# A change to a kernel

A Trainium2 kernel in raw Bass. Each change is traced through the code before it is run; then its result is given, and at the end why.

## The inputs

From the reference program:

~~~python
D_MODEL = 1024
BATCH = 1
SEQ = 256
DEPTH = 2
CHUNK = 64
EPS = 1e-6
POOL_WINDOWS = (2, 4, 8, 16)
POOL_GROUP = D_MODEL // 4
POOL_WIDTH = 4 * POOL_GROUP
SGU_LEN = 128
SGU_HEAD_DIM = 128
SGU_WIDTH = D_MODEL
SGU_HEADS = SGU_WIDTH // SGU_HEAD_DIM
GLA_HEADS = 4
GLA_KW = D_MODEL // 2
GLA_VW = D_MODEL
GLA_DK = GLA_KW // GLA_HEADS
GLA_DV = GLA_VW // GLA_HEADS
GLA_RANK = 16
GLA_TAU = 16.0
SB_HEAD_DIM = 128
SB_WIDTH = D_MODEL
SB_HEADS = SB_WIDTH // SB_HEAD_DIM
SB_QBLOCK = 128
EVEN_SIZES = (POOL_WIDTH, SGU_WIDTH, SGU_WIDTH, POOL_WIDTH + SGU_WIDTH)
ODD_SIZES = (GLA_KW, GLA_KW, GLA_VW, GLA_RANK, SB_WIDTH, SB_WIDTH, SB_WIDTH, GLA_VW + SB_WIDTH)
EVEN_IN = sum(EVEN_SIZES)
ODD_IN = sum(ODD_SIZES)
EVEN_MIX = POOL_WIDTH + SGU_WIDTH
ODD_MIX = GLA_VW + SB_WIDTH
N_EVEN = (DEPTH + 1) // 2
N_ODD = DEPTH // 2
DEPTH_2 = 1
MIX_WIDTH = D_MODEL
D_CONV = MIX_WIDTH // 2
D_SSM = MIX_WIDTH - D_CONV
CONV_HEAD_DIM = 64
CONV_HEADS = D_CONV // CONV_HEAD_DIM
def setup_inputs(seed=0):
    out = dict(first_inputs(seed))
    for name, value in second_inputs(seed + 1).items():
        if name != "x":
            out[name + "_2"] = value
    return out
def setup_inputs(seed=0):
    import zlib
    import numpy as np
    out = dict(_drawn_inputs(seed))
    spreads = {}
    factors = {'pool_scale': 4.191,
     'sgu_norm_g': 8.0,
     'sgu_b': 3.499,
     'gla_gate_b': 8.0,
     'gla_norm_g': 8.0,
     'ffn1_norm_2': 7.069,
     'lambda_re_2': 64.0,
     'lambda_im_2': 22.832,
     'log_dt_2': 26.8,
     'ssm_b_re_2': 32.608,
     'ssm_b_im_2': 33.008,
     'ssm_c_re_2': 34.808,
     'ssm_c_im_2': 32.248,
     'glu_b_2': 28.426,
     'out_norm_conv_2': 27.477,
     'out_norm_ssm_2': 24.925,
     'ffn2_norm_2': 8.0}
    for name, (base, spread) in spreads.items():
        noise = np.random.default_rng([zlib.crc32(name.encode()), seed]).standard_normal(out[name].shape)
        drawn = base * np.exp(spread * noise) if base else spread * noise
        out[name] = __import__('jax').numpy.asarray(drawn.astype(out[name].dtype))
    for name, factor in factors.items():
        out[name] = (out[name] * factor).astype(out[name].dtype)
    return out
~~~

## The kernel

This version passes the check below. Parts that the changes do not touch are left out, as marked.

~~~python
from contextlib import ExitStack
import numpy as np
import concourse.bass as bass
from concourse import mybir
F32 = mybir.dt.float32
F32R = mybir.dt.float32r
U32 = mybir.dt.uint32
I32 = mybir.dt.int32
ALU = mybir.AluOpType
ACT = mybir.ActivationFunctionType
MUL, ADD, SUB, MAX, MIN = ALU.mult, ALU.add, ALU.subtract, ALU.max, ALU.min
P = 128
T = 256
D = 1024
EPS = 1e-6
TWO_PI = 6.283185307179586
TP_HI = 6.28125
TP_LO = TWO_PI - TP_HI
MAGIC = 12582912.0
GELU_C = 2.0 * 0.7978845608028654
RING = 10
NH, NL = 4, 4
AHEAD_H, AHEAD_L = 3, 2
WORDS = 20496
RSQRT_MAGIC = 1595932665.0
R_C0, R_C1 = 0.703952253, 2.38924456
R_Q1, R_Q2 = 10.0 / (3.0 * R_C0 ** 2), 5.0 / R_C0 ** 4
R_S = 1.0 / (R_C0 * 0.375 * R_C0 ** 4) ** 2
C_ID, C_ONE, C_NU, C_NONE, C_IC, C_T, C_M2, C_K = 0, 128, 256, 384, 512, 640, 896, 898
C_I32 = 902
C_ALL = 934
def constants():
    c = np.zeros((P, C_ALL), np.float32)
    i = np.arange(P)
    c[:, C_ID:C_ID + P] = np.eye(P)
    c[:, C_ONE:C_ONE + P] = 1.0
    c[:, C_NU:C_NU + P] = np.where(i[:, None] >= i[None, :], -1.0, 0.0)
    c[:, C_NONE:C_NONE + P] = -1.0
    t = np.arange(16)
    ic = np.stack([1.0 / np.minimum(t + 1, w) for w in (2, 2, 4, 4, 8, 8, 16, 16)])
    c[:, C_IC:C_IC + 128] = ic.reshape(1, 128)
    c[:, C_T:C_T + T] = np.arange(T)
    c[:, C_I32:C_I32 + 32] = np.eye(P)[:, :32] + np.eye(P)[:, 32:64] + np.eye(P)[:, 64:96] + np.eye(P)[:, 96:]
    c[:, C_K] = 1.0
    c[:, C_K + 1] = np.pi / 2
    c[:, C_K + 2] = 0.0
    c[:, C_K + 3] = 0.0
    return c
EORD = (4, 5, 6, 7, 0, 1, 2, 3)
ADA_PE = (1, 3, 6, 9, 12)
class Eng:
    def __init__(self, e, steps):
        self.e, self.steps, self.n, self.seen = e, steps, 0, {}
    def wait_ge(self, sem, value):
        if value > self.seen.get(sem.name, 0):
            self.seen[sem.name] = value
            self.e.wait_ge(sem, value)
    def step(self, ins):
        ins.then_inc(self.steps, 1)
        self.n += 1
        return self.steps, self.n
class Side:
    def __init__(self):
        self.gens, self.due, self.rate = [], 0, 3
    def run(self, n):
        self.due += n
        while self.due >= 1 and self.gens:
            if next(self.gens[0], "end") == "end":
                self.gens.pop(0)
            else:
                self.due -= 1
        if not self.gens:
            self.due = 0
    def flush(self):
        while self.gens:
            self.run(1)
def idle(n):
    for _ in range(n):
        yield
def unit_list(I):
    units = []
    def cols(name, W, c0, n=256, k=8):
        units.append((name, W[0:k * P, c0:c0 + n].rearrange("(k p) n -> p k n", p=P), k, n))
    def half_k(name, W, r0, c0):
        units.append((name, W[r0:r0 + 512, c0:c0 + 512].rearrange("(k p) n -> p k n", p=P), 4, 512))
    def rows(name, W, r0):
        units.append((name, W[r0:r0 + 256, :].rearrange("(k p) n -> p k n", p=P), 2, 1024))
    def pair(name, Wa, Wb, r0, c0):
        units.append((name, [W[r0:r0 + 512, c0:c0 + 256].rearrange("(k p) n -> p k n", p=P) for W in (Wa, Wb)], 4, 512))
    def ada(W, n0, n1):
        return [("ada", W[256 * r:256 * r + 256, 1024 * cc:1024 * cc + 1024].rearrange("(k p) n -> p k n", p=P),
                 2, 1024) for cc in range(n0, n1) for r in range(4)]
    def weave(side, from_, clear=0):
        main = units[from_:]
        del units[from_:]
        k = 0
        for i, u in enumerate(main):
            while k < len(side) and (2 * k + 1) * (len(main) - clear) <= 2 * i * len(side):
                units.append(side[k])
                k += 1
            units.append(u)
        units.extend(side[k:])
    def ffn(tag, Wg, Wu, Wd):
        for b in range(12):
            if b < 11:
                pair(f"{tag}g{b}", Wg, Wu, 0, 256 * b)
                pair(f"{tag}u{b}", Wg, Wu, 512, 256 * b)
            if b > 0:
                rows(f"{tag}d{b - 1}", Wd, 256 * (b - 1))
    ew, ow, wi = I["even_in_w"][0], I["odd_in_w"][0], I["w_in_2"][0]
    a0, a1, a2 = I["ada_w"][0], I["ada_w"][1], I["w_mod_2"][0]
    units += ada(a0, 1, 2) + ada(a0, 0, 1)
    at = len(units)
    for j in range(4):
        half_k(f"v{j}", ew, 512 * (j % 2), 2048 + 512 * (j // 2))
    for j in range(4):
        cols(f"a{j}", ew, 256 * j)
    for j in range(4):
        cols(f"u{j}", ew, 1024 + 256 * j)
    for j in EORD:
        if j == 0:
            units.append(("pool", I["pool_w"][0].rearrange("g (k p) n -> p (g k) n", p=P), 8, 256))
        cols(f"eg{j}", ew, 3072 + 256 * j)
    for i, j in enumerate(EORD):
        rows(f"eo{i}", I["even_out_w"][0], 256 * j)
    weave(ada(a0, 2, 3) + ada(a1, 0, 2), at, 3)
    at = len(units)
    for j in range(4):
        cols(f"qk{j}", ow, 256 * j)
    for j in range(4):
        half_k(f"gv{j}", ow, 512 * (j % 2), 1024 + 512 * (j // 2))
    for j in range(8):
        cols(f"og{j}", ow, 5136 + 256 * j)
    for j in range(4):
        half_k(f"sv{j}", ow, 512 * (j % 2), 4112 + 512 * (j // 2))
    for j in range(4):
        cols(f"sq{j}", ow, 2064 + 256 * j)
        cols(f"sk{j}", ow, 3088 + 256 * j)
    for j in range(8):
        rows(f"oo{j}", I["odd_out_w"][0], 256 * j)
    weave(ada(a1, 2, 3) + ada(a2, 0, 4), at, 3)
    at = len(units)
    ffn("f1", I["ffn1_w_gate_2"][0], I["ffn1_w_up_2"][0], I["ffn1_w_down_2"][0])
    weave(ada(a2, 4, 8), at, 3)
    for name, c0 in (("wu0", 1536), ("wu1", 1792), ("wc0", 512), ("wv0", 1024), ("wb0", 0), ("wc1", 768),
                     ("wv1", 1280), ("wb1", 256)):
        cols(name, wi, c0)
    cols("glu", I["glu_w_2"][0], 0, 512, 4)
    for j in range(4):
        rows(f"wo{j}", I["w_out_2"][0], 256 * j)
    at = len(units)
    ffn("f2", I["ffn2_w_gate_2"][0], I["ffn2_w_up_2"][0], I["ffn2_w_down_2"][0])
    weave(ada(a2, 8, 9), at)
    return units
def ada_places(units, tails):
    at = {}
    summed, added = [], []
    def add(key):
        while added:
            at.setdefault(key, []).append(("add", added.pop(0)))
    def total(key):
        while summed:
            c = summed.pop(0)[0]
            at.setdefault(key, []).append(("sum", c))
            added.append(c)
    def half(key, m):
        if m % 8 == 0:
            total(key)
            add(key)
        at.setdefault(key, []).append(("half", m))
        if m % 8 == 7:
            summed.append([m // 8, False])
    for key, ms in (("p0", (0, 2, 4)), ("p1", (5, 7)), ("p2", (8, 10)), ("p3", (11,)), ("p4", (13, 14, 15))):
        for m in ms:
            at.setdefault(key, []).append(("half", m))
    m, held = 0, []
    for nm, *_ in units:
        if nm == "ada":
            m += 2
            if m > 16:
                held += [m - 2, m - 1]
        else:
            add(nm)
            if summed and summed[0][1]:
                total(nm)
            for c in summed:
                c[1] = True
            for x in held:
                half(nm, x)
            held = []
            if nm in tails:
                key = "tail " + nm
                total(key)
                add(key)
    return at
def build(nc, I, out):
    ctx = ExitStack()
    with ctx:
        def sb(name, shape, dt=F32):
            return ctx.enter_context(nc.sbuf_tensor(name, shape, dt))
        def sem(name):
            return ctx.enter_context(nc.semaphore(name))
        ring = sb("ring", [P, RING, 1024])
        WH = sb("WH", [P, NH, 1024], F32R)
        WL = sb("WL", [P, NL, 1024], F32R)
        hh = sb("hh", [P, 8, T], F32R)
        hl = sb("hl", [P, 8, T], F32R)
        YH = sb("YH", [P, 3, 2, T], F32R)
        YL = sb("YL", [P, 3, 2, T], F32R)
        GRH = sb("GRH", [P, 8, 16], F32R)
        GRL = sb("GRL", [P, 8, 16], F32R)
        GRW = sb("GRW", [P, 8, 16])
        xT = sb("xT", [P, 8, T])
        SQT = sb("SQT", [P, 8, T])
        RS = sb("RS", [P, 64])
        RR = sb("RR", [P, 16])
        cst = sb("cst", [P, C_ALL])
        VC = sb("VC", [P, 300])
        MOD = sb("MOD", [P, 24 + 24 + 72])
        PC = sb("PC", [P, 64])
        ACC = sb("ACC", [P, 1024])
        AR = sb("AR", [P, WORDS])
        pacc = ctx.enter_context(nc.psum_tensor("pacc", [P, 8, T], F32))
        pw = [ctx.enter_context(nc.psum_tensor(f"pw{i}", [P, 512], F32)) for i in range(4)]
        def ar(off, n):
            return AR[:, off:off + n]
        def v3(ap, a):
            return ap.rearrange("p (a n) -> p a n", a=a)
        def f2(ap):
            return ap.rearrange("p a n -> p (a n)")
# ... lines 231 to 249 left out
        VR = v3(AR[:, 0:4 * P], 4)
# ... lines 251 to 257 left out
        def col(name, i=0, n=1):
            return VC[:, rows[name] + i:rows[name] + i + n]
        def pack_loads(dma_start, a, s):
            r = 0
            for name, src, n in packs[a]:
                flat = src
                while len(flat.shape) > 1:
                    names = " ".join("abcd"[:len(flat.shape)])
                    flat = flat.rearrange(f"{names} -> ({names})")
                dma_start(VR[r:r + n, a, :], flat.rearrange("(r n) -> r n", n=P)).then_inc(s, 16)
                r += n
# ... lines 269 to 273 left out
        NPIECE = 2 * len(main)
        def ada_done(m):
            n = sum(x <= m for x in ADA_PE)
            return (s_adp, n) if m in ADA_PE else (s_ada, m + 1 - n)
        def slot(g):
            return ring[:, g % RING, :]
        s_ring = [sem(f"s_ring{i}") for i in range(RING)]
        def loads(g):
            src = units[g // 2][1]
            return len(src) if type(src) is list else 1
        def landed(g):
            return s_ring[g % RING], 16 * sum(loads(x) for x in range(g % RING, g + 1, RING))
        def half_of(n):
            return 2 * main[n // 2] + n % 2
# ... lines 288 to 359 left out
        def used(name, half=1):
            return s_use, 2 * index[name] + half + 1
        XN = AR[:, 512:512 + 2048].rearrange("p (a n) -> p a n", a=2)
        XR = AR[:, 8192:8192 + 2048].rearrange("p (a n) -> p a n", a=2)
        E_SWR, E_SWT, E_BB = 17792, 16768, 18816
        GLW = [AR[32 * q:32 * q + 16, 19840:20096] for q in range(2)]
        swT, swR, bB = v3(ar(E_SWT, 1024), 8), v3(ar(E_SWR, 1024), 8), ar(E_BB, 1024)
        DTR = AR[0:16, 2560:2688]
        M0, M1, M2 = MOD[:, 0:24], MOD[:, 24:48], MOD[:, 48:120]
        SIL, sil_e = PC[:, 16:32], PC[:, 32:48]
        DTC, GS, EBL, HG, NGB = PC[:, 0:16], PC[:, 48:56], PC[:, 32:48], PC[:, 32:40], PC[:, 40:44]
# ... lines 371 to 373 left out
        GT = v3(ar(0, 4096), 16)
        VV, UU = v3(ar(4096, 2048), 2), v3(ar(6144, 2048), 8)
        AP_, S1, S2 = v3(ar(8192, 2176), 8), v3(ar(10368, 2176), 8), v3(ar(12544, 2176), 8)
        YP = v3(ar(14720, 2048), 8)
        TMP = [ar(17792, 512), ar(18304, 512)]
        GV, SV_ = v3(ar(4096, 2048), 2), v3(ar(10240, 2048), 2)
        SQ_, SK_ = v3(ar(6144, 2048), 8), v3(ar(8192, 2048), 8)
        GQ, GK = ar(12288, 1024), ar(13312, 1024)
        T0, T1, T2, T3, T4, T5 = (ar(14336 + 1024 * i, 1024) for i in range(6))
        GLT = [AR[32 * q:32 * q + 16, 4096:4352] for q in range(2)]
        BC = T1.rearrange("p (c n) -> p c n", n=64)
        AT = T5.rearrange("p (b h t) -> p b h t", b=2, h=4)
        KT = v3(T4[:, 0:512], 4)
        ST = v3(GK, 4)
        KE, QS = (x.rearrange("p (h n) -> p h n", h=4)[:, :, 0:P] for x in (T1, T0))
        EBH = EBL.rearrange("p (h c) -> p h c", c=4)
        YC = v3(ar(16384, 2048), 8)
        SBE = [ar(18432 + 768 * i, 384) for i in range(2)]
        SBP = [ar(18432 + 768 * i + 384, 384) for i in range(2)]
        COS, SIN, MK = (v3(ar(2048 + 1024 * i, 1024), 16) for i in range(3))
        BIN = [[v3(ar(5120 + 2048 * h + 1024 * i, 1024), 8) for i in range(2)] for h in range(2)]
        CL = [v3(ar(9216 + 2560 * i, 2560), 16) for i in range(2)]
        SM = [v3(ar(9216 + 2560 * i, 2048), 16) for i in range(2)]
        CM = [ar(4096 + 512 * i, 512) for i in range(2)]
        TOEP = v3(ar(14336, 2048), 16)
        BK = [v3(ar(16384 + 512 * i, 512), 16) for i in range(2)]
        BR = [v3(ar(14336 + 256 * i, 256), 16) for i in range(2)]
        CR = [v3(ar(14848 + 256 * i, 256), 4) for i in range(2)]
        BU = [v3(ar(15360 + 256 * i, 256), 16) for i in range(2)]
        CU = [v3(ar(15872 + 256 * i, 256), 16) for i in range(2)]
        XP = [ar(17408 + 1280 * i, 1280) for i in range(2)]
        DREP = ar(20128, 16)
        LC = v3(ar(20160, 16 * 12), 12)
        PW = [v3(ar(19968 + 80 * i, 80), 5) for i in range(2)]
        TX, TK = v3(ar(4096, 1024), 16), v3(ar(2048, 1024), 16)
        PS = [[ar(512 * i, 512) for i in range(4)], [ar(5120 + 512 * i, 512) for i in range(4)]]
        SH = [[v3(ar(7168 + 1024 * h + 512 * i, 512), 8) for i in range(2)] for h in range(2)]
        SY = [PS[h][2] for h in range(2)]
        UR, ZP = v3(ar(16384, 1024), 16), v3(ar(17408, 1032), 4)
        BG = [v3(ACC[:, 512 * i:512 * i + 512], 2) for i in range(2)]
        YCV, YS = v3(ar(18440, 1024), 4), v3(ar(19464, 1024), 4)
        OUT, FX = v3(ar(4096, 2048), 2), v3(ar(6144, 2048), 8)
        LA_, TH, _, SN, CN, LT1, LT2, LT3, CFR, CFI, LX1, LX2 = (LC[:, i, :] for i in range(12))
        XNW = ar(512 * 3, T)
        def fbuf(blk, m):
            return ar(512 * (blk % 4) + T * m, T)
# ... lines 420 to 428 left out
        def y_free(i):
            return y_user[i - 3] if i >= 3 else (s_use, 0)
        L_EVEN, L_ODD, L_F1, L_MIX, L_F2 = range(5)
        LAST_H = [None, "eg3", "sk3", "f1u10", "wb1"]
        X_FIN = {L_EVEN: 0, L_ODD: 8, L_F1: 24, L_MIX: 32, L_F2: 40}
        SQ_FIN = {L_EVEN: 0, L_ODD: 16, L_F1: 24, L_MIX: 40, L_F2: 48}
        OUTS = {L_EVEN: "eo", L_ODD: "oo", L_F1: "f1d", L_MIX: "wo", L_F2: "f2d"}
        TAIL = {L_EVEN: "eo7", L_ODD: "oo7", L_F1: "f1d10", L_MIX: "wo3", L_F2: "f2d10"}
        def acc_done(L, q):
            return (s_acc, 3 * L + q + 1) if q < 3 else used(TAIL[L])
        def urs(copy, j, quadrants):
            pb = v3(pw[place[f"wu{j}"]][:, :], 2).rearrange("p m (c s) -> p m c s", s=4)
            to = UR[:, 8 * j:8 * j + 8, :].rearrange("p (m q) c -> p m q c", q=4)
            for q in quadrants:
                for b in range(4):
                    last = copy(to[32 * b:32 * b + 32, :, q, :], pb[32 * q:32 * q + 32, :, :, 3 - b])
            return last
# ... lines 446 to 448 left out
        def _(eng):
# ... lines 450 to 467 left out
            def back(name):
                order.append(place[name])
            def close(ins, *names):
                ins.then_inc(s_fill, 1)
                fill_n[0] += 1
                for name in names:
                    full[name] = (s_fill, fill_n[0])
            def mm(o, a, b, start=True, stop=True):
                return eng.matmul(o, a, b, start=start, stop=stop, skip_group_check=True)
            def mm3(o, a, b, start, stop):
                mm(o, a[0], b[0], start, False)
                mm(o, a[0], b[1], False, False)
                return mm(o, a[1], b[0], False, stop)
            def warm(n, name):
                pb = open_(name, (s_fill, fill_n[0] + 1))
                for _ in range(n):
                    last = mm(pb[:, 0:P], ident, ones)
                close(last, name)
            def ada(key):
                for what, c in plan.get(key, ()):
                    if what == "sum":
                        pb = open_(f"ada{c}", (s_chk, c - 1), True)
                        p.wait_ge(*ada_done(8 * c + 7))
                        for j in range(4):
                            last = mm(v3(pb[32 * j:32 * j + 32, 0:T], 8), ones[:, 0:32],
                                      v3(ACC[:, :], 8)[:, :, 32 * j:32 * j + 32])
                        close(last, f"ada{c}")
                    elif what == "add":
                        back(f"ada{c}")
            def unit(name):
                ada(name)
                k = cur[0]
                cur[0] += 1
                assert units[main[k]][0] == name, (name, units[main[k]][0])
                return k, units[main[k]][2] // 2
            def piece(n, a):
                side.run(side.rate)
                p.wait_ge(s_lo, n + 1)
                return v3(WH[:, n % NH, :], a), v3(WL[:, n % NL, :], a)
            def hpair(L, k, sl=slice(0, T)):
                p.wait_ge(s_hl, 8 * L + k + 1)
                return hh[:, k, sl], hl[:, k, sl]
            def mm3s(L, k, outs, stationary, start, stop):
                p.wait_ge(s_hh, 8 * L + k + 1)
                for i, (o, a) in enumerate(zip(outs, stationary)):
                    mm(o, a[0], hh[:, k, :], start[i], False)
                    mm(o, a[1], hh[:, k, :], False, False)
                p.wait_ge(s_hl, 8 * L + k + 1)
                for o, a in zip(outs, stationary):
                    last = mm(o, a[0], hl[:, k, :], False, stop)
                return last
            def cols_T(L, name, until=None):
                k, a = unit(name)
                pb = open_(name, until)
                for half in range(2):
                    H, Lo = piece(2 * k + half, a)
                    for kk in range(4):
                        last = mm3s(L, 4 * half + kk, [pb[:, 0:T], pb[:, T:2 * T]],
                                    [(H[:, kk, m * P:m * P + P], Lo[:, kk, m * P:m * P + P]) for m in range(2)],
                                    (half == 0 and kk == 0, False), half == 1 and kk == 3)
                    last.then_inc(s_use, 1)
                full[name] = used(name)
# ... lines 530 to 543 left out
            def cols_N(L, tag):
                for c in range(2):
                    names = [f"{tag}{2 * c + m}" for m in range(2)]
                    bks = [open_(nm) for nm in names]
                    wide(L, names[0], bks, 0)
                    wide(L, names[1], bks, 4)
                    for nm in names:
                        full[nm] = used(names[1])
            sqr_n = [0]
            def stats(pb, w, i, at, first, stop):
                p.wait_ge(s_sq, at + 1)
                for m in range(2):
                    for r in (slice(0, 64), slice(64, P)):
                        last = mm(pb[r, P * m:P * m + 64], SQT[:, i, P * m + r.start:P * m + r.stop], w,
                                  first and m == 0, stop)
                last.then_inc(s_sqr, 1)
                sqr_n[0] += 1
            def spread(name, c, z, until=None, hold=False):
                pb = open_(name, until, hold)
                p.wait_ge(s_r, z)
                for m in range(2):
                    last = mm(pb[:, m * P:m * P + P], RS[:, c + m:c + m + 1].to_broadcast([P, P]), ident)
                close(last, name)
            def out_rows(L, name, i, first, last_, tail=None, mid=None):
# ... lines 568 to 571 left out
                def product(W, h, n):
                    sl = slice(n * P, n * P + P)
                    return mm3(pacc[:, n, :], (W[0][:, 0, sl], W[1][:, 0, sl]), (YH[:, i % 3, h, :], YL[:, i % 3, h, :]),
                               first and h == 0 and n % 2 == 0, last_ and h == 1)
                if tail is not None:
                    W = [piece(2 * k + h, a) for h in range(2)]
# ... lines 578 to 587 left out
                for h in range(2):
                    W = piece(2 * k + h, a)
# ... lines 590 to 596 left out
                def sums(q):
                    for k in (2 * q, 2 * q + 1):
                        w = ones[:, 0:64] if weights is None else weights[:, k, :].unsqueeze(2).to_broadcast([P, 2, 32])
                        stats(st["pb"][:, 0:256], w, k, SQ_FIN[L] + k, k == 0, k == 7)
                def tail(q, h):
                    if q == 0 and h == 0:
                        st["pb"] = open_(f"fin{L}", None, True)
                    if weights is not None and q >= 2 and h == 0:
                        sums(q - 2)
                    if q == 3 and h == 1:
                        if weights is None:
                            sums(0)
                            sums(1)
                        sums(2)
                        sums(3)
                        full[f"fin{L}"] = (s_sqr, sqr_n[0])
                return tail
            def norm_mod(L, z):
                ada("tail " + TAIL[L - 1])
                back(f"fin{L - 1}")
                if L >= L_MIX:
                    warm(5, f"warm{L}a")
                spread(f"r{L}", 0, z, (s_u, 8 * L + 8), True)
                warm(4, f"warm{L}b")
                back(f"r{L}")
            n0, n1, n2, n3 = pack_n
            def ada_half(m):
                c, g = m // 8, 2 * ada_units[m // 2] + m % 2
                p.wait_ge(s_silu, 1)
                p.wait_ge(*landed(g))
                for j in range(8):
                    last = mm(pacc[:, j, c * P:c * P + P], slot(g)[:, j * P:j * P + P],
                              SIL[:, m % 8:m % 8 + 1].to_broadcast([P, P]), m == 1 and j % 2 == 0, False)
                last.then_inc(s_adp, 1)
            def ada_sum(c, js, name):
                for j in js:
                    last = mm(pacc[:, j, c * P:c * P + P], (ACC, ACC2)[c][:, j * P:j * P + P], ones, False, True)
                close(last, name)
# ... lines 635 to 640 left out
            def turn(x, name):
                for q in range(4):
                    pb = open_(f"{name}{q}")
                    for kk in range(2):
                        for m in range(2):
                            last = eng.transpose(pb[:, kk * T + m * P:kk * T + m * P + P],
                                                 x[:, m, (2 * q + kk) * P:(2 * q + kk) * P + P], ident)
                    close(last, f"{name}{q}")
# ... lines 649 to 800 left out
            def scores(h):
                pb = open_(f"sc{h}", None, True)
                mm(pb[:, 0:256], SK_[:, h, 0:128], SQ_[:, h, :])
                close(mm(pb[:, 256:384], SK_[:, h, 128:256], SQ_[:, h, 128:256], False, True), f"sc{h}")
            def weights(h):
                pb, sp = pw[place[f"sc{h}"]], SBP[h % 2]
                p.wait_ge(s_spm, 2 * h + 2)
                mm(pb[:, 0:256], negU, sp[:, 0:256], False, False)
                mm(pb[:, 128:256], negones, sp[:, 256:384], False, False)
                close(mm(pb[:, 256:384], negU, sp[:, 256:384], False, True), f"sw_{h}")
                back(f"sc{h}")
            def outs(h, pb):
                o, w = pb[:, (h % 2) * T:(h % 2) * T + T], SBE[h % 2]
                p.wait_ge(s_wm, 2 * h + 2)
                mm(o, SV_[:, 0, h * P:h * P + P], w[:, 0:256], h % 2 == 0, False)
                mm(o[:, 128:256], SV_[:, 1, h * P:h * P + P], w[:, 256:384], False, True).then_inc(s_sbo, 1)
# ... lines 817 to 872 left out
                def turn(blk):
                    pb = open_(f"{tag}t{blk}", (s_yl, y0 + blk + 1))
                    for m in range(2):
                        p.wait_ge(*gone[f"{tag}b{blk}{m}"])
                        for n in range(2):
                            last = eng.transpose(pb[:, n * T + m * P:n * T + m * P + P],
                                                 fbuf(blk, m)[:, n * P:n * P + P], ident)
                    close(last, f"{tag}t{blk}")
# ... lines 881 to 894 left out
            def xnew_back():
                yield from idle(3)
                back("xnew")
                yield
# ... lines 899 to 911 left out
            def s5_in(h):
                bks = [open_(f"si{h}{i}") for i in range(2)]
                if h == 0:
                    for i in range(2):
                        for q in range(4):
                            p.wait_ge(*gone[f"bt{i}{q}"])
                p.wait_ge(s_ura, h + 1)
                p.wait_ge(s_urd, h + 1)
                for i in range(2):
                    for n in range(8):
                        last = mm(bks[i][:, 64 * n:64 * n + 64], BIN[h][i][:, n, :], UR[:, 8 * h + n, :], n == 0, True)
                    close(last, f"si{h}{i}")
# ... lines 924 to 939 left out
            def s5_turn(h):
                bks = [open_(f"yt{h}{a}") for a in range(2)]
                p.wait_ge(*gone[f"sy{h}"])
                for a in range(2):
                    r = slice(64 * a, 64 * a + 64)
                    for j in range(4):
                        last = eng.transpose(bks[a][:, 64 * j:64 * j + 64], SY[h][r, P * j:P * j + P], ident[r, r])
                    close(last, f"yt{h}{a}")
# ... lines 948 to 983 left out
            def ssm_sums():
                pb = open_("ss")
                for n in range(4):
                    stats(pb[:, 0:256], ones[:, 0:64], 4 + n, 36 + n, n == 0, n == 3)
                full["ss"] = (s_sqr, sqr_n[0])
# ... lines 989 to 1007 left out
        def _(eng):
# ... lines 1009 to 1011 left out
            def act(dst, src, func=ACT.Copy, **kw):
                return eng.activation(dst, src, func, **kw)
            def cut(n):
                while cut_n[0] < NPIECE and cut_n[0] <= n + AHEAD_H:
                    i = cut_n[0]
                    cut_n[0] += 1
                    s.wait_ge(s_use, i - NH + 1)
                    s.wait_ge(*landed(half_of(i)))
                    act(WH[:, i % NH, :], slot(half_of(i))).then_inc(s_hi, 1)
            def unit(name):
                k = cur[0]
                cur[0] += 1
                assert units[main[k]][0] == name, (name, units[main[k]][0])
                return k
            def pieces(name):
                k = unit(name)
                for h in range(2):
                    if h == 0 or name not in TAIL.values():
                        cut(2 * k + h)
                    side.run(side.rate)
            def cut_on(L):
                cut(2 * index[TAIL[L]] + 1)
            def evac(name, dst, **kw):
                s.wait_ge(*full[name])
                act(dst, pw[place[name]][:, :] if "src" not in kw else kw.pop("src"), **kw).then_inc(
                    s_bank[place[name]], 1)
            def yhigh(i, src, ready):
                s.wait_ge(*ready)
                s.wait_ge(*y_free(i))
                act(f2(YH[:, i % 3]), src).then_inc(s_yh, 1)
            def modulate(L, sh, ks=range(8)):
                for k in ks:
                    s.wait_ge(s_u, 8 * L + k + 1)
                    if L > 0:
                        s.wait_ge(*used(LAST_H[L]))
                    act(hh[:, k, :], SQT[:, k, :], ACT.Identity, bias=sh[:, k:k + 1]).then_inc(s_hh, 1)
            def squares(L, ns=range(8)):
                for n in ns:
                    s.wait_ge(s_x, X_FIN[L] + n + 1)
                    act(SQT[:, n, :], xT[:, n, :], ACT.Square).then_inc(s_sq, 1)
# ... lines 1052 to 1076 left out
            act(RR[:, :], RS[:, 32:48], ACT.Exp).then_inc(s_rr, 1)
            cut(-AHEAD_H)
            s.wait_ge(s_mod, 2)
            s.wait_ge(s_u, 8)
            modulate(L_EVEN, M0[:, 0:8], range(4))
            cut(1 - AHEAD_H)
            s.wait_ge(*gone["ada1"])
            modulate(L_EVEN, M0[:, 0:8], range(4, 8))
            eng.preload_act_table_set("silu_and_others")
            def v_squares():
                for m in range(2):
                    s.wait_ge(*gone["v3"])
                    act(f2(YP[:, 4 * m:4 * m + 4, :]), VV[:, m, :], ACT.Square,
                        accum_out=PC[:, 56 + m:57 + m]).then_inc(s_vsq, 1)
                    yield
# ... lines 1092 to 1184 left out
            def gate(j):
                pieces(f"og{j}")
                evac(f"og{j}", f2(GT[:, 2 * j:2 * j + 2, :]), func=ACT.Silu)
# ... lines 1188 to 1205 left out
            def sq(q):
                pieces(f"sq{q}")
                evac(f"sq{q}", SQ_[:, 2 * q:2 * q + 2, :], src=v3(pw[place[f"sq{q}"]][:, :], 2),
                     scale=float(P) ** -0.5)
            def sk(q):
                pieces(f"sk{q}")
                evac(f"sk{q}", SK_[:, 2 * q:2 * q + 2, :], src=v3(pw[place[f"sk{q}"]][:, :], 2))
            def scores(h):
                e = SBE[h % 2]
                s.wait_ge(*full[f"sc{h}"])
                s.wait_ge(s_sbo, h - 1)
                s.wait_ge(*s.step(act(e, pw[place[f"sc{h}"]][:, 0:384], ACT.Abs)))
                s.wait_ge(*s.step(act(e, e, ACT.Exp, scale=-1.0)))
                act(e, e, ACT.Ln, bias=one_c).then_inc(s_sc, 1)
            def weights(h):
                s.wait_ge(*full[f"sw_{h}"])
                act(SBE[h % 2], pw[place[f"sc{h}"]][:, 0:384], ACT.Exp).then_inc(s_bank[place[f"sc{h}"]], 1)
            def gated(j):
                return (s_yf, 9 + j) if j < 4 else gone[f"so{j - 4}"]
# ... lines 1225 to 1249 left out
            def zeros(off, n):
                act(ar(off, n), one_c.to_broadcast([P, n]), scale=0.0).then_inc(s_tz, 1)
# ... lines 1252 to 1359 left out
            def s5_rows(h):
                evac(f"sy{h}", SY[h].rearrange("p (j q c) -> p q j c", j=4, q=4),
                     src=pw[place[f"sy{h}"]][:, :].rearrange("p (q j c) -> p q j c", j=4, q=4))
            def s5_turn(h):
                for m in range(2):
                    evac(f"yt{h}{m}", YS[:, 2 * h + m, :].rearrange("p (c j) -> p j c", j=4),
                         src=v3(pw[place[f"yt{h}{m}"]][:, 0:T], 4))
            def gelu(h, part):
                e = f2(SQT[:, 4 + 2 * h:6 + 2 * h, :])
                if part == 0:
                    s.wait_ge(s_hl, 8 * L_MIX + 8)
                    s5_turn(h)
                    s.wait_ge(*gone[f"yt{h}0"])
                    s.wait_ge(*gone[f"yt{h}1"])
                    act(e, f2(YS[:, 2 * h:2 * h + 2, :]), ACT.Square).then_inc(s_ge, 1)
                else:
                    s.wait_ge(s_gelu, 2 * h + 1)
                    act(e, e, ACT.Tanh, scale=0.5).then_inc(s_ge, 1)
# ... lines 1378 to 1385 left out
            def conv_squares(j):
                s.wait_ge(s_hl, 8 * L_MIX + 8)
                s.wait_ge(s_cv, j + 1)
                for n in (2 * j, 2 * j + 1):
                    act(SQT[:, n, :], YCV[:, n, :], ACT.Square).then_inc(s_sq, 1)
# ... lines 1391 to 1421 left out
            def times_norm(ks):
                for k in ks:
                    act(FX[:, k, :], xT[:, k, :], scale=col("final_norm", k)).then_inc(s_fx, 1)
# ... lines 1425 to 1436 left out
        def _(eng):
# ... lines 1438 to 1441 left out
            def cut(n):
                while low_n[0] < NPIECE and low_n[0] <= n + AHEAD_L:
                    i = low_n[0]
                    low_n[0] += 1
                    v.wait_ge(s_use, i - NL + 1)
                    v.wait_ge(s_hi, i + 1)
                    tt(WL[:, i % NL, :], slot(half_of(i)), WH[:, i % NH, :].bitcast(F32), SUB).then_inc(s_lo, 1)
            def ada(key, a=0, b=99):
                for what, c in plan.get(key, ())[a:b]:
# ... lines 1451 to 1471 left out
            def unit(name):
                k = cur[0]
                cur[0] += 1
                assert units[main[k]][0] == name, (name, units[main[k]][0])
                return k
            def pieces(name, mid=None):
                k, todo = unit(name), len(plan.get(name, ()))
                for h in range(2):
                    cut(2 * k + h)
                    if h == 0:
                        ada(name, 0, todo - 1)
                    else:
                        ada(name, max(todo - 1, 0))
                    side.run(side.rate)
                    if h == 0 and mid is not None:
                        mid()
            def ylow(i, src):
                v.wait_ge(s_yh, i + 1)
                tt(f2(YL[:, i % 3]), src, f2(YH[:, i % 3]).bitcast(F32), SUB).then_inc(s_yl, 1)
            def rsqrt(dst, src, scale, w, t, bank=None, signal=True, eps=EPS):
                a = ts(t, src, scale * R_S, eps * R_S, MUL, ADD)
                if bank is None:
                    v.wait_ge(*v.step(a))
                else:
                    a.then_inc(s_bank[place[bank]], 1)
                    v.wait_ge(*gone[bank])
                return newton(dst, w, t, signal)
# ... lines 1499 to 1513 left out
            def norm(L):
                pb = pw[place[f"fin{L}"]]
                v.wait_ge(*full[f"fin{L}"])
                return rsqrt(RS[:, 0:2], pb[:, 0:256:128], 1.0 / D, RS[:, 2:4], RS[:, 4:6], f"fin{L}")
            def mod_cols(c, m, gname, goff=0):
                v.wait_ge(s_hl, 8 * mods[0])
                v.wait_ge(*gone[f"ada{c + 1}"])
                v.wait_ge(*v.step(stt(out=GS, in0=m[:, 8:16], scalar=1.0, in1=col(gname, goff, 8), op0=ADD, op1=MUL)))
                v.wait_ge(*gone[f"ada{c}"])
# ... lines 1523 to 1536 left out
            def update(L, g):
                for q in range(4):
                    v.wait_ge(*acc_done(L, q))
                    v.wait_ge(s_x, X_FIN[L])
                    for n in (2 * q, 2 * q + 1):
                        stt(out=xT[:, n, :], in0=pacc[:, n, :], scalar=g[:, n:n + 1], in1=xT[:, n, :],
                            op0=MUL, op1=ADD).then_inc(s_x, 1)
                v.wait_ge(s_x, X_FIN[L] + 8)
            def first_add(c, to, j0, n, name):
                v.wait_ge(*full[name])
                tt(MOD[:, to:to + n].unsqueeze(2), pacc[:, j0:j0 + n, c * P:c * P + 1],
                   col("ada_b", to, n).unsqueeze(2), ADD).then_inc(s_mod, 1)
            def first_lows(ks):
                for k in ks:
                    v.wait_ge(s_hh, k + 1)
                    stt(out=hl[:, k, :], in0=SQT[:, k, :], scalar=M0[:, k:k + 1], in1=hh[:, k, :].bitcast(F32),
                        op0=ADD, op1=SUB).then_inc(s_hl, 1)
# ... lines 1554 to 1582 left out
            first_add(1, 0, 0, 4, "ada1a")
            cut(-AHEAD_L)
            v.wait_ge(s_mod, 2)
            v.wait_ge(s_u, 8)
            first_lows(range(4))
            first_add(1, 4, 4, 4, "ada1")
            cut(1 - AHEAD_L)
            v.wait_ge(*gone["ada1"])
            first_lows(range(4, 8))
            def v_norm():
                yield from idle(2)
                v.wait_ge(s_vsq, 2)
                r = rsqrt(PC[:, 58:60], PC[:, 56:58], 1.0 / D, PC[:, 60:62], PC[:, 62:64], signal=False)
                yield
                for m in range(2):
                    v.wait_ge(*r)
                    ts(VV[:, m, :], VV[:, m, :], PC[:, 58 + m:59 + m], None, MUL).then_inc(s_vh, 1)
                    yield
# ... lines 1601 to 1766 left out
            def scores(h):
                v.wait_ge(s_sc, h + 1)
                v.wait_ge(s_sbo, h - 1)
                stt(out=SBP[h % 2], in0=pw[place[f"sc{h}"]][:, 0:384], scalar=0.0, in1=SBE[h % 2],
                    op0=MAX, op1=ADD).then_inc(s_sp, 1)
# ... lines 1772 to 1807 left out
            def update_x():
                v.wait_ge(*gone["xnew"])
                v.wait_ge(s_hl, 8 * L_F1 + 8)
                for k in range(8):
                    stt(out=xT[:, k, :], in0=xT[:, k, :], scalar=fg[:, k:k + 1], in1=XNW,
                        op0=MUL, op1=MUL).then_inc(s_x, 1)
                    if k % 2 == 1:
                        yield
            def s5_coefs():
# ... lines 1817 to 1827 left out
                R, Q = PW
# ... lines 1829 to 1871 left out
            def s5_weights():
                R, Q = PW
# ... lines 1874 to 1887 left out
            def s5_kernel():
                R, Q = PW
                yield from idle(1)
                v.wait_ge(s_bk, 2)
                for i in range(2):
                    for q in range(4):
                        v.wait_ge(*full[f"bt{i}{q}"])
                yield from products(CL[0], CU[0], R, CU[1], Q, ADD, 5, s_cl)
                yield from products(CL[1], CU[1], R, CU[0], Q, SUB, 5, s_cl)
# ... lines 1897 to 1937 left out
            def half_gate(c, m):
                v.wait_ge(*gone[f"ada{c}"])
                v.wait_ge(*v.step(ts(HG, m, 0.5, None, MUL)))
# ... lines 1941 to 1966 left out
            def conv_gate(j):
                y = YCV[:, 2 * j:2 * j + 2, :]
                v.wait_ge(*gone[f"wb{j}"])
                v.wait_ge(*taps[j])
                tt(y, y, BG[j], MUL).then_inc(s_cv, 1)
            def scale_half(tiles, name, gname):
                rb = pw[place[name]][:, 0:T]
                v.wait_ge(*full[name])
                for n in range(4):
                    a = stt(out=tiles[:, n, :], in0=tiles[:, n, :], scalar=col(gname, n), in1=rb, op0=MUL, op1=MUL)
                    if n == 1:
                        a.then_inc(s_nrm, 1)
                    elif n == 3:
                        a.then_inc(s_bank[place[name]], 1)
            def s5_states(h):
                p1, p2, p3, p4 = PS[h]
                C_, S_, K_ = (f2(x[:, 8 * h:8 * h + 8, :]) for x in (COS, SIN, MK))
# ... lines 1984 to 2029 left out
            def copy(dst, src):
                return eng.tensor_copy(dst, src)
            def gelu(h):
                y, e = f2(YS[:, 2 * h:2 * h + 2, :]), f2(SQT[:, 4 + 2 * h:6 + 2 * h, :])
                v.wait_ge(s_ge, 2 * h + 1)
                v.wait_ge(*v.step(ts(e, e, GELU_C * 0.044715, GELU_C, MUL, ADD)))
                yield
                tt(e, e, y, MUL).then_inc(s_gelu, 1)
                if h == 1:
                    conv_gate(1)
                yield
                v.wait_ge(s_ge, 2 * h + 2)
                stt(out=y, in0=e, scalar=1.0, in1=y, op0=ADD, op1=MUL).then_inc(s_gelu, 1)
                yield
# ... lines 2044 to 2056 left out
            def gate_0():
                conv_gate(0)
                yield
# ... lines 2060 to 2121 left out
            def mask(ap, heads, how):
                return eng.affine_select(out=ap, in_=ap, compare_op=how, fill=0.0, base=0,
                                         pattern=([[0, heads]] if heads else []) + [[1, P]], channel_multiplier=-1)
# ... lines 2125 to 2164 left out
        def _(eng):
# ... lines 2166 to 2168 left out
            for i, (nm, src, k, n) in enumerate(units):
                for h in range(2):
                    g = 2 * i + h
                    old = g - RING
                    if old in piece_at:
                        y.wait_ge(s_lo, piece_at[old] + 1)
                    elif old in ada_at:
                        y.wait_ge(*ada_done(ada_at[old]))
                    if type(src) is list:
                        for e, part in enumerate(src):
                            eng.dma_start(v3(slot(g), 2)[:, :, 256 * e:256 * e + 256],
                                          part[:, 2 * h:2 * h + 2, :]).then_inc(s_ring[g % RING], 16)
                    else:
                        eng.dma_start(v3(slot(g), k // 2), src[:, h * k // 2:(h + 1) * k // 2, :]).then_inc(
                            s_ring[g % RING], 16)
            for m in range(2):
                for q in range(2):
# ... lines 2186 to 2190 left out
_INS = ["x", "c", "ada_w", "ada_b", "norm_g", "even_in_w", "pool_w", "pool_scale", "sgu_norm_g", "sgu_w", "sgu_b",
# ... lines 2192 to 2196 left out
def kernel(**inputs):
# ... lines 2198 to 2203 left out
    for name, a in given.items():
        arrays[f"in_{name}"] = a
        aps[name] = nc.dram_tensor(f"in_{name}", a.shape, mybir.dt.from_np(a.dtype), kind="ExternalInput").ap()
    out = nc.dram_tensor("out_0", (1, T, D), F32, kind="ExternalOutput").ap()
# ... lines 2208 to 2211 left out
~~~

## The check

Each version is built for the chip and then run in the instruction-level simulator with its race detector on. The run must end, and the outputs must be finite and agree with the reference within bounds. A version can fail by a data race, a semaphore race, a deadlock, NaN or inf, wrong values, a read of memory that it has not written, or a refusal by the build. The simulator fills memory that was never written with NaN and refuses most reads of bytes that still belong to an earlier tile.

## Change 1, to the kernel above

~~~diff
--- before.py
+++ after.py
@@ -18,9 +18,9 @@
 TP_LO = TWO_PI - TP_HI
 MAGIC = 12582912.0
 GELU_C = 2.0 * 0.7978845608028654
-RING = 10
-NH, NL = 4, 4
-AHEAD_H, AHEAD_L = 3, 2
+RING = 8
+NH, NL = 5, 5
+AHEAD_H, AHEAD_L = 4, 3
 WORDS = 20496
 RSQRT_MAGIC = 1595932665.0
 R_C0, R_C1 = 0.703952253, 2.38924456
~~~

### Trace

1. The hunks.
   - `RING` 10→8: the shape of `ring`, the number of `s_ring` semaphores, `slot(g)`, `landed(g)`, and `old = g - RING` in the load loop.
   - `NH, NL` 4→5: the shapes of `WH` and `WL`, the indices `i % NH` and `i % NL`, and the waits `s_use >= i - NH + 1` and `s_use >= i - NL + 1`.
   - `AHEAD_H` 3→4, `AHEAD_L` 2→3: how far the two `cut` functions run ahead.

2. Space per partition. `ring` goes from 40960 to 32768 bytes. `WH` and `WL` go from 16384 to 20480 bytes each. The sum is 73728 bytes before and after, so there is no growth. Two semaphores fewer are made.

3. Can a WH or WL slot be overwritten early? Piece 5 writes `WH[:, 0, :]` after `s_use >= 1`, so PE has finished piece 0. PE had waited `s_lo >= 1`, so the vector read of WH 0 is also over. Piece 6 waits for 2. WL piece 5 waits `s_use >= 1` too. `piece` indexes with the same constants. Closed.

4. Is the look-ahead consistent with PE? At `cut(n)`, ACT needs `s_use >= n+4-5+1 = n`; before it was `n+3-4+1 = n`. Vector needs `n+3-5+1 = n-1`; before it was `n+2-4+1 = n-1`. Both are unchanged. Vector at `cut(n)` needs `s_hi >= n+4`, and ACT reaches piece n+3 in its `cut(n-1)`, as before. At a tail, ACT skips the second cut; its `cut(2k)` has made piece 2k+4, which is exactly what vector's `cut(2k+1)` takes. Closed.

5. Are ring slots reused safely? Load g=8 has old=0, an ada half, and waits `ada_done(0)`. Piece 0 is g=16 in slot 0; it waits for ada half 8, and `landed(16)` is 16·3=48. Piece 1 is g=17. A main slot is released by `s_lo`, which vector raises after waiting for `s_hi`, so both readers are done. A pair load adds 32, and `loads(x)` counts it. Each total is the full count, and the next increments follow the consumers. No semaphore race is found.

6. Startup. `cut(-AHEAD_H)` still makes piece 0 and `cut(1-AHEAD_H)` piece 1; the vector calls match. Halves 0 to 7 load at once, and 8 to 15 as earlier ones finish. Nothing printed needs more than eight resident. `cut(0)` on ACT reaches piece 4, at g=22 because the first woven ada unit stands before v2; it needs old ada half 14, an initial one. Closed.

7. Can the shorter ring deadlock with woven ada units? Put an ada unit at g0, g0+1 before main unit k. Piece 2k is g0+2, and piece 2k+4 is g0+6+2x, where x counts ada units before k+1 and k+2. Vector consumes the first ada half after `cut(2k)` and the second after `cut(2k+1)`, through `ada(name, 0, todo - 1)` and the rest. With x=2, piece 2k+4 sits at g0+10; the in-order load queue would first need g0+1 released, which comes only after `cut(2k+1)`, which needs piece 2k+4. That would be a cycle.

8. Does x=2 occur? The weave rule gives these positions.
   - Section 1 (12 in 26): 2,4,6,8,10,12,15,17,19,21,23,25.
   - Section 2 (20 in 33): 1,3,5,6,8,10,11,13,15,16,18,19,21,23,24,26,28,29,31,33.
   - FFN 1 (16 in 30): 1,3,5,7,9,11,13,15,16,18 and on to 30.
   - FFN 2 has only four, far apart.

   Three in a row never occur, and section ends leave a gap. So x is at most 1.

9. With x=1, piece 2k+4 is g0+8 and needs only g0, the first ada half. The plan puts the two halves last, so the first runs in the h=0 call, before `cut(2k+1)`. Vector's `cut(2k)` needs piece 2k+3, at most g0+7, which needs g0-1, the older piece 2k-1. Piece 2k+5 at g0+9 needs the second half, run after `cut(2k+1)`, and the low cut there needs only 2k+4. The cycle does not close.

10. A tighter coupling remains: ACT in unit k now waits for vector in the same unit. A vector side step at h=0 that waited for an ACT side step at h=1 could hang. For `v_norm`, `s_vsq >= 2` comes from `v_squares`, which has two steps, and `v_norm` itself idles two steps before that wait. The other side schedules are partly left out, as are the body of vector's `ada` and `out_rows`; nothing printed shows an inversion.

11. At tail eo7, `cut_on` reaches 2k+5. One ada unit before qk1 puts that piece seven halves after piece 2k, so it needs piece 2k-1, already lowered. Closed.

12. No fault is found. The riskiest point is the load at g0+8 over an ada half, closed by `ada(name, 0, todo - 1)` standing before the second `cut`. The remaining risk is a hang through an unprinted side schedule. Forecast: it passes.

Verdict before the run: it passes the check (chance of passing: 71 in 100).

### Result

The version passed the check. It also gave the right result on a Trainium2 chip.

## Why change 1 passed

A near version deadlocked:

~~~text
DeadlockException: Deadlock detected!
simulate(): machine quiescent with 27 timeline(s) still parked — deadlock:
  core 0 I-11126: parked on SemWait { wait: SyncWait { sync_type: semaphore, id: 137, ant_name: Some("s_bank1"), wait_mode: sem_ge_imm, wait_value: Some(5), wait_reg: None }, receive_overhead_ns: 8 }
  core 0 I-11245: parked on SemWait { wait: SyncWait { sync_type: semaphore, id: 125, ant_name: Some("s_ada"), wait_mode: sem_ge_imm, wait_value: Some(12), wait_reg: None }, receive_overhead_ns: 0 }
[cut]
~~~

From that version to this one:

~~~diff
--- before.py
+++ after.py
@@ -19,7 +19,7 @@
 MAGIC = 12582912.0
 GELU_C = 2.0 * 0.7978845608028654
-RING = 6
-NH, NL = 6, 6
-AHEAD_H, AHEAD_L = 5, 4
+RING = 8
+NH, NL = 5, 5
+AHEAD_H, AHEAD_L = 4, 3
 WORDS = 20496
 RSQRT_MAGIC = 1595932665.0
~~~

The tightest point is a woven ada half that stands in the ring while `cut` looks ahead. Loads issue in order, and the load of g waits for the user of g - `RING`.

The first woven ada unit stands before v2 as g=20, 21 (halves 16, 17). Then v2 is g=22, 23, v3 is 24, 25, a second ada unit is 26, 27, and a0 begins at g=28 (piece 8).

Near version: vector's `cut(4)` in v2 reaches piece 4+4=8, at g=28. The load queue first stops at g=26, whose old is 20. `ada_done(16)` is `s_ada` >= 17-5=12, the wait in the message. Vector consumes half 16 only after `cut(4)`, so the cycle closes. That the parked `s_ada` wait is this load is worked out from the count. The `s_bank1` wait is likely downstream.

This version: `cut(4)` reaches only piece 7 at g=25, whose old is 17, piece 1. Then `ada(name, 0, todo - 1)` runs half 16, which frees g=28 before `cut(5)` needs piece 8. The rule comes from the code: the farthest piece a `cut` waits for, woven halves included, must need no slot that the same engine frees only after that `cut`. The message confirms it.

The trace in hindsight. The forecast was right. Steps 7 to 9 decided it: they name the cycle that the near version fell into and show why three woven ada units in a row would be needed here. The weave positions, ring totals and thresholds recount correctly, with x read as in step 7, for an ada unit that stands before unit k.

Step 9 rests partly on the body of vector's `ada`, which is left out. Step 10 rests on unprinted side schedules, the `rate` where `v_squares` starts included. The passing run settles step 10's open doubt for the simulator, and the right result on the chip agrees with it.

To carry over. When a ring is made shorter or a look-ahead longer, place every unit in ring positions, interleaved side units included. Check that the farthest piece a `cut` waits for needs no slot that the same engine frees only after that `cut`.
